# A change to a kernel

A Trainium2 kernel in raw Bass. Each change is traced through the code before it is run; then its result is given, and at the end why.

## The inputs

From the reference program:

~~~python
D_MODEL = 1024
BATCH = 1
SEQ = 512
DEPTH = 1
PLE_DIM = 256
NSA_HEADS = 8
NSA_GROUPS = 2
NSA_HPG = NSA_HEADS // NSA_GROUPS
HEAD_DIM = 64
CMP_LEN = 32
CMP_STRIDE = 16
CMP_HIDDEN = 256
SEL_LEN = 64
SEL_TOP = 16
WINDOW = 512
Q_BLOCK = 128
FORCE_SCORE = 1e4
CONV_CH = 512
CONV_WIDTH = 31
D_FF = 2816
FFN_CONV_WIDTH = 3
EPS = 1e-6
NEG = -1e30
NSA_Q = NSA_HEADS * HEAD_DIM
NSA_KV = 3 * 2 * NSA_GROUPS * HEAD_DIM
NSA_GATE = 3 * NSA_HEADS
CONV_IN = 2 * CONV_CH
MERGE = 2 * D_MODEL
N_IN = NSA_Q + NSA_KV + NSA_GATE + CONV_IN + MERGE
IN_SPLITS = (NSA_Q, NSA_Q + NSA_KV, NSA_Q + NSA_KV + NSA_GATE, NSA_Q + NSA_KV + NSA_GATE + CONV_IN)
DEPTH_2 = 2
N_MIXERS = 2
N_HEADS = 16
HEAD_DIM_2 = D_MODEL // N_HEADS
CONV_WIDTH_2 = 3
D_FF_2 = 4 * D_MODEL
N_ATTN = (DEPTH_2 + 1) // 2
N_CONV = DEPTH_2 // 2
RMS_EPS = 1e-6
NEG_INF = -1e30
_drawn_inputs = setup_inputs
def setup_inputs(seed=0):
    out = dict(first_inputs(seed))
    for name, value in second_inputs(seed + 1).items():
        if name != "x":
            out[name + "_2"] = value
    return out
def setup_inputs(seed=0):
    import zlib
    import numpy as np
    out = dict(_drawn_inputs(seed))
    spreads = {}
    factors = {'cmp_pos_k': 64.0,
     'cmp_pos_v': 8.0,
     'conv_b': 2.876,
     'conv_ln_b': 5.488,
     'b_conv_out': 3.117,
     'ffn_conv_b': 2.696,
     'g_ple': 5.619}
    for name, (base, spread) in spreads.items():
        noise = np.random.default_rng([zlib.crc32(name.encode()), seed]).standard_normal(out[name].shape)
        drawn = base * np.exp(spread * noise) if base else spread * noise
        out[name] = __import__('jax').numpy.asarray(drawn.astype(out[name].dtype))
    for name, factor in factors.items():
        out[name] = (out[name] * factor).astype(out[name].dtype)
    return out
~~~

## The kernel

This version passes the check below. Parts that the changes do not touch are left out, as marked.

~~~python
import math
from contextlib import ExitStack
import numpy as np
import concourse.bass as bass
from concourse import mybir
P = 128
S = 512
D = 1024
DC = D // P
HD = 64
NEG = -1e30
EPS = 1e-6
RAW = 3
RING = 3
ROT = 7
NB = 7
# ... lines 17 to 24 left out
QB = S // P
# ... lines 26 to 35 left out
def layout_units():
# ... lines 37 to 54 left out
    stage("forget", 1)
# ... lines 56 to 68 left out
    U = layout_units()
# ... lines 70 to 77 left out
    U = layout_units()
# ... lines 79 to 84 left out
def group_sizes():
    U = layout_units()
    sizes = {"cmp_in": 5, "w_out": 2, "ffn_up0": 4, "forget": 4, "fox_out": 2, "mlp1_up0": 5, "conv3": 5, "conv3_out": 3,
             "mlp2_up0": 5}
    return {**{U[stage]: n for stage, n in sizes.items()}, U["ple1"] + 2: 5, U["ple2"] + 2: 5}
def bank_table():
    U = layout_units()
    bank = {}
# ... lines 93 to 95 left out
        bank[glu_unit(t)] = (4, 5, 6, 0, 1, 2, 3, 0)[t]
    for n in range(4):
        bank[kv_unit(n)] = (1, 2, 3, 0)[n]
    bank[U["q0"]], bank[U["gates"]] = 2, 0
    for u in range(U["pairs"], U["mix"]):
        bank[u] = u % 2
# ... lines 102 to 105 left out
    for u in range(U["w_out"], U["forget"]):
# ... lines 107 to 109 left out
    bank.update(zip(range(U["forget"], U["fox"] + 3), (2, 4, 5, 6)))
    for u in range(U["fox"] + 3, U["fox_out"]):
        bank[u] = u % 2
# ... lines 113 to 117 left out
    before, holder = {}, {}
    for u in sorted(bank):
        before[u] = holder.get(bank[u])
# ... lines 121 to 139 left out
    for u0 in sorted(groups):
# ... lines 141 to 152 left out
def build(nc, x_in, p_in, weights, vectors, out):
    U = layout_units()
    GROUPS = group_sizes()
    BANK, BANK_BEFORE = bank_table()
    SLOT_DONE = slot_table(GROUPS)
    with ExitStack() as ctx:
# ... lines 159 to 170 left out
        xg_hi = sb("xg_hi", [P, DC, S], F32R)
        xg_lo = sb("xg_lo", [P, DC, S], F32R)
# ... lines 173 to 175 left out
        sq = sb("sq", [P, 2, S])
        sq_sum = sb("sq_sum", [P, 1, S])
# ... lines 178 to 187 left out
        mean_col = sb("mean_col", [P, 1])
# ... lines 189 to 271 left out
        ps = ctx.enter_context(nc.psum_tensor("ps", [P, 8, S], F32))
# ... lines 273 to 275 left out
        unit_done = sem("unit_done")
        group_used = sem("group_used")
        bank_free = sem("bank_free")
        vec_loaded, p_loaded, out_stored = (sem(n) for n in ("vec_loaded", "p_loaded", "out_stored"))
        x_loaded = [sem(f"x_loaded{c}") for c in range(len(X_PARTS))]
        first_loaded, first_hi, first_ready = sem("first_loaded"), sem("first_hi"), sem("first_ready")
        gain_loaded = sem("gain_loaded")
        c_pool, c_dve, c_act = sem("const_pool"), sem("const_dve"), sem("const_act")
        squared, summed = sem("squared"), sem("summed")
        ssq_done, rms_done, inv_done, bcast_done, r_done = (
            sem(f"norm_{n}") for n in ("ssq", "rms", "inverse", "broadcast", "r"))
        prep_hi, prep_lo = sem("prep_hi"), sem("prep_lo")
        post_t, post_x = sem("post_t"), sem("post_x")
        final_x = sem("final_x")
        def stage_sems(stage, *names):
            return {n: sem(f"{stage}_{n}") for n in names}
        s_glu = stage_sems("glu", "t", "sig", "pad")
        s_cmp = stage_sems("cmp", "dup", "blk", "hi", "lo", "gelu", "turned", "ghi", "glo", "out", "khi", "klo")
        s_kv = stage_sems("kv", "hi", "lo", "turned", "zero")
        s_gate = stage_sems("gate", "sig", "turned", "ready")
        s_mrg = stage_sems("merge", "sig", "conv")
        s_ln = stage_sems("ln", "sum", "mean", "cent", "sq", "acc", "var", "sd", "inv", "bc", "n", "act", "hi", "lo")
        s_mix = stage_sems("mix", "a", "b", "hi", "lo")
        att_names = ("scores", "peak", "exps", "inv", "probs", "turned", "hi", "lo", "pv", "ohi", "olo")
        A1 = stage_sems("nsa", *att_names, "q", "qhi")
        s_cs = stage_sems("cmp_att", "scores", "sub", "exp", "stat", "probs")
        A2 = stage_sems("fox", *att_names, "qk", "qkhi", "vturned", "vhi", "vlo", "crow")
        s_fg = stage_sems("forget", "dve", "act")
        s_ffn = stage_sems("ffn", "tap", "conv", "t2", "gelu", "h", "hhi", "t")
        s_mlp = stage_sems("mlp", "t", "r", "s", "hi")
        s_ple = stage_sems("ple", "phi", "plo", "epe", "e", "t", "sig", "g")
        s_c3 = stage_sems("c3", "t", "zz", "z2", "tap", "y", "hi")
        def vcol(name, i, n=1):
# ... lines 309 to 314 stand in the diff
        @block.sync
        def _(sp):
            def load(u):
                slot = u % RAW
                if u >= RAW:
                    sp.wait_ge(w_ready, u - RAW + 1)
                sp.dma_start(w_raw[:, slot:slot + 1, :].rearrange("p a n -> p (a n)"),
                             weights[ds(u, 1)].rearrange("a p n -> (a p) n")).then_inc(w_loaded[slot], 16)
            def load_x(c):
                a, b = X_PARTS[c]
                sp.dma_start(X[:, a:b, :], x_in[:, a:b, :]).then_inc(x_loaded[c], 16)
            load_x(0)
            sp.dma_start(w_raw[:, 0, UW // 2:UW], weights[0, :, UW // 2:UW]).then_inc(w_loaded[0], 16)
            load_x(1)
            load(1)
            load_x(2)
            load_x(3)
            load_x(4)
            sp.dma_start(vec[:, DC:NVEC], vectors[:, DC:NVEC]).then_inc(vec_loaded, 16)
            for u in range(2, U["end"]):
                load(u)
            for m in range(DC):
                sp.wait_ge(post_x, 5 * DC + m + 1)
                sp.dma_start(out[:, m:m + 1, :], X[:, m:m + 1, :]).then_inc(out_stored, 16)
            sp.wait_ge(out_stored, 16 * DC)
        @block.gpsimd
        def _(pool):
            pool.memset(ident[:], 0.0).then_inc(c_pool, 1)
            pool.memset(causal[:], 0.0).then_inc(c_pool, 1)
            pool.memset(cmask[:], 0.0).then_inc(c_pool, 1)
            pool.memset(valid[:], 1.0).then_inc(c_pool, 1)
# ... lines 346 to 371 left out
            def add_squares(n, m0, m1):
                for m in range(m0, m1):
                    pool.wait_ge(squared, DC * (n - 1) + m + 1)
                    if m > 1:
                        pool.wait_ge(summed, (DC - 1) * (n - 1) + m - 1)
                    pool.tensor_tensor(sq_sum[:], sq_sum[:], sq[:, m % 2:m % 2 + 1, :], ALU.add).then_inc(summed, 1)
# ... lines 378 to 383 left out
            for n, u0, embed in ((5, U["forget"], False), (7, U["mlp1_up0"], False), (9, U["ple1"] + 2, True),
# ... lines 385 to 394 left out
                add_squares(n, 4, 6)
                low(u + 1)
                add_squares(n, 6, DC)
                u += 2
            while u < U["end"]:
                low(u)
                u += 1
        @block.tensor
        def _(pe):
            def three(o, w, x, wl, xl, start, stop):
                pe.matmul(o, w, x, start=start, stop=False)
                pe.matmul(o, w, xl, start=False, stop=False)
                return pe.matmul(o, wl, x, start=False, stop=stop)
            def wblock(u, k):
                return w_hi[:, u % RING, k * P:(k + 1) * P], w_lo[:, u % RING, k * P:(k + 1) * P]
            def weights_here(u):
                pe.wait_ge(w_ready, u + 1)
            def bank_here(u):
                if BANK_BEFORE[u] is not None:
                    pe.wait_ge(bank_free, BANK_BEFORE[u] + 1)
            def part(u, k0, k1, xh=xg_hi, xl=xg_lo, n=DC, ready=None):
                if k0 == 0:
                    weights_here(u)
                    bank_here(u)
                for k in range(k0, k1):
                    if ready is not None:
                        ready(k)
                    wh, wl = wblock(u, k)
                    mm = three(ps[:, BANK[u], :], wh, xh[:, k, :], wl, xl[:, k, :], k == 0, k == n - 1)
                if k1 == n:
# ... lines 425 to 431 stand in the diff
                        ready(k)
                    for t in range(*(tiles or (0, size))):
                        u, pos = u0 + (k * size + t) // DC, (k * size + t) % DC
                        if u == 0 and pos == 0:
                            pe.wait_ge(first_ready, 1)
                        elif pos == (DC // 2 if u == 0 else 0):
                            weights_here(u)
                        if k == 0:
                            bank_here(u0 + t)
# ... lines 441 to 457 stand in the diff
                for tb in range(QB):
# ... lines 459 to 468 stand in the diff
            pe.wait_ge(c_dve, 4)
            for _ in range(EARLY_IDLE):
# ... lines 471 to 481 stand in the diff
                    pe.wait_ge(s_cmp["lo"], kv + 1)
                weights_here(uu)
                for c in range(4):
                    o = ps[0:2 * NC1, 4 + kv, 0:2 * P]
                    xh, xl = blk_hi[:, kv, 4 * i + c, :], blk_lo[:, kv, 4 * i + c, :]
                    wh, wl = (w[:, uu % RING, c * 2 * P:(c + 1) * 2 * P] for w in (w_hi, w_lo))
                    mm = three(o, xh, wh, xl, wl, i == 0 and c == 0, i == 3 and c == 3)
                mm.then_inc(unit_done, 1)
            def hidden_turn(kv):
                pe.wait_ge(s_cmp["gelu"], kv + 1)
                if kv:
                    pe.wait_ge(s_cmp["glo"], 1)
                for half in range(2):
                    mm = pe.transpose(ps[:, 6, kv * P + half * 64:kv * P + half * 64 + 2 * NC1], hid[:, kv, half * P:(half + 1) * P],
                                      ident[0:2 * NC1, 0:2 * NC1])
                mm.then_inc(s_cmp["turned"], 1)
            def values_turn(j):
                pe.wait_ge(bank_free, kv_unit(2 + j) + 1)
                if j:
                    pe.wait_ge(s_kv["lo"], 4)
                for tb in range(QB):
                    mm = pe.transpose(ps[:, 3, tb * P:(tb + 1) * P], T2[:, j, tb * P:(tb + 1) * P], ident[:])
                mm.then_inc(s_kv["turned"], 1)
            for t in range(1, 4):
                unit(glu_unit(t))
            for i in range(4):
                hidden(0, i)
                unit(glu_unit(4 + i))
            for n in range(4):
                hidden(1, n)
# ... lines 512 to 521 left out
            for half in range(2):
                wh, wl = wblock(uu, half)
                three(ps[:, 4, 0:2 * NC1], wh, hid_hi[:, 0, half, :], wl, hid_lo[:, 0, half, :], half == 0, half == 1)
            for half in range(2):
                cols = slice(2 * P + half * P, 2 * P + (half + 1) * P)
                mm = three(ps[0:2 * NC1, 5, 0:P], hid_hi[:, 1, half, :], w_hi[:, uu % RING, cols], hid_lo[:, 1, half, :],
# ... lines 528 to 530 left out
            def gates_turn():
                pe.wait_ge(s_gate["sig"], 1)
                for tb in range(QB):
                    mm = pe.transpose(ps[:, 4, tb * 32:(tb + 1) * 32], ln_sum[0:32, tb * P:(tb + 1) * P], ident[0:32, 0:32])
# ... lines 535 to 646 left out
            for tb in range(QB):
                mm = pe.matmul(ps[:, 3, tb:tb + 1], T[:, 1, tb * P:(tb + 1) * P], mean_ch[:, 0:1], start=True, stop=True)
            mm.then_inc(s_ln["var"], 1)
            fill(4)
            pe.wait_ge(s_ln["inv"], 1)
            for tb in range(QB):
                mm = pe.matmul(ps[:, 3, tb * P:(tb + 1) * P], rms_c[:, 1, tb:tb + 1].to_broadcast([P, P]), ident[:], start=True, stop=True)
            mm.then_inc(s_ln["bc"], 1)
            pe.wait_ge(A1["olo"], 4)
            def mix_nsa(u):
                weights_here(u)
                bank_here(u)
                for k in range(4):
                    wh, wl = wblock(u, k)
                    three(ps[:, BANK[u], :], wh, o_hi[:, k, :], wl, o_lo[:, k, :], k == 0, k == 3)
            def mix_conv(u):
                for k in range(4):
                    wh, wl = wblock(u, 4 + k)
                    mm = three(ps[:, MIX_CONV[BANK[u]], :], wh, xg_hi[:, k, :], wl, xg_lo[:, k, :], k == 0, k == 3)
                mm.then_inc(unit_done, 1)
            u0 = U["mix"]
            for u in range(u0, u0 + 3):
                mix_nsa(u)
            pe.wait_ge(s_ln["lo"], 4)
            for u in range(u0, u0 + 3):
                mix_conv(u)
            for u in range(u0 + 3, U["w_out"]):
                mix_nsa(u)
                mix_conv(u)
            def mixed_here(k):
                pe.wait_ge(s_mix["lo"], k + 1)
            u0 = U["w_out"]
            group(u0, 0, DC, y_hi, y_lo, mixed_here)
            for u in range(u0 + GROUPS[u0], U["ffn_up0"]):
                unit(u, y_hi, y_lo)
# ... lines 682 to 692 stand in the diff
                    for u in range(u0, u0 + 2 * FF1_PARTS[p]):
                        unit(u)
                else:
                    hidden0 = U[f"ffn_up{p}"]
                    def hidden_here(k, hidden0=hidden0):
                        pe.wait_ge(bank_free, hidden0 + 2 * k + 2)
                    for u in range(u0, u0 + DC):
                        unit(u, h_hi[:, p % 2], h_lo[:, p % 2], FF1_PARTS[p], hidden_here if u == u0 else None)
            def embed_tiles(n, t0, t1):
                for t in range(t0, t1):
                    uu, m, u = U[f"ple{n}"] + t // 4, t % 4, U[f"ple{n}"] + 2 + t % 4
                    if m == 0:
                        weights_here(uu)
                    if t < 4:
                        bank_here(u)
                    else:
                        pe.wait_ge(s_ple["e"], DC * n + t - 4 + 1)
                    for k in range(2):
                        wh, wl = wblock(uu, 2 * m + k)
                        mm = three(ps[:, BANK[u], :], wh, p_hi[:, k, :], wl, p_lo[:, k, :], k == 0, k == 1)
                    if m < 3:
                        mm.then_inc(s_ple["epe"], 1)
                    else:
                        mm.then_inc(unit_done, 1)
            pe.wait_ge(s_ple["plo"], 1)
            embed_tiles(0, 0, 3)
            norm_sums(3)
            embed_tiles(0, 3, 5)
            norm_spread(3)
            embed_tiles(0, 5, DC)
            pe.wait_ge(s_ple["e"], DC)
            pe.wait_ge(prep_lo, DC * 3)
            for u in range(U["ple0"] + 2, U["forget"]):
                unit(u)
            def idle(u0, n):
                for _ in range(n):
                    pe.matmul(ps[:, BANK[u0], :], ident_r[:], ident_r[:].unsqueeze(1).to_broadcast([P, QB, P]), start=True, stop=True)
            def between(n, u0):
                bank_here(u0)
                idle(u0, 8)
                norm_sums(n)
                idle(u0, 2)
# ... lines 735 to 741 stand in the diff
            def fill(n):
                for at in range(made[0], made[0] + n):
                    part(u0 + at // DC, at % DC, at % DC + 1)
                made[0] += n
            def fox_here(k):
                pe.wait_ge(A2["olo"], CREDIT + 2 * k + 2)
            def fill_out(k):
                group(U["fox_out"], k, k + 1, fo_hi, fo_lo, fox_here)
            fill(ahead)
            def fox_pair(p):
                par = p % 2
                q, k = (fq_hi[:, par, :], fq_lo[:, par, :]), (fk_hi[:, par, :], fk_lo[:, par, :])
                def scores(qi):
                    e, n = 8 * p + 2 * qi, (qi + 1) * P
                    pe.wait_ge(A2["exps"], e + 2)
                    qs = slice(qi * P, n)
                    for t, (a, b) in enumerate(((q[0][:, qs], k[0]), (q[0][:, qs], k[1]), (q[1][:, qs], k[0]), (ones_r, c_head))):
                        for hd in range(2):
                            rows = slice(hd * HD, (hd + 1) * HD)
                            pe.matmul(ps[:, 2 + hd, 0:n], a[rows, :], b[rows, 0:n], start=t == 0, stop=False)
                    for hd in range(2):
                        pe.matmul(ps[:, 2 + hd, qs], ident_r[:], causal_r[:], start=False, stop=True).then_inc(A2["scores"], 1)
                def v_turn():
                    pe.wait_ge(bank_free, u0 + 3 * p + 3)
                    pe.wait_ge(A2["lo"], CREDIT + 8 * p)
                    for tb in range(QB):
                        mm = pe.transpose(ps[:, 4, tb * P:(tb + 1) * P], fv[:, 0, tb * P:(tb + 1) * P], ident[:])
                    mm.then_inc(A2["vturned"], 1)
                def turn(hd, kb):
                    e = 8 * p + 4 * hd + kb
# ... lines 772 to 779 left out
                    pe.wait_ge(A2["lo"], 8 * p + 4 * hd + kb + 1 + CREDIT)
                    o = ps[:, 6 + hd, kb * P:S]
                    ph, pl = (t[:, kb % 2, kb * P:S] for t in (fpt_hi, fpt_lo))
                    pe.matmul(o, fv_hi[:, kb, :], ph, start=kb == 0, stop=False)
                    pe.matmul(o, fv_hi[:, kb, :], pl, start=False, stop=False)
                    pe.matmul(o, fv_lo[:, kb, :], ph, start=False, stop=kb == QB - 1).then_inc(A2["pv"], 1)
                def more(i):
                    if p < 7:
                        fill(FOX_FILL[p][i])
                    elif i < DC - 1:
                        fill_out(i)
                pe.wait_ge(bank_free, u0 + 3 * p + 2)
                pe.wait_ge(A2["crow"], p + 1)
                scores(0); more(0)
                scores(1); v_turn(); more(1)
                scores(2); more(2)
                scores(3); more(3)
                pe.wait_ge(A2["vlo"], p + 1)
                pe.wait_ge(A2["olo"], p * 2 + 1)
                turn(0, 0); turn(0, 1); more(4); pv(0, 0); turn(0, 2); more(5); pv(0, 1); turn(0, 3); more(6); pv(0, 2)
                turn(1, 0); pv(0, 3); turn(1, 1); more(7)
                pe.wait_ge(A2["olo"], p * 2 + 2)
                pv(1, 0); turn(1, 2); more(8); pv(1, 1); turn(1, 3); more(9); pv(1, 2); more(10); pv(1, 3); more(11)
            for p in range(8):
                fox_pair(p)
            u0 = U["fox_out"]
            group(u0, DC - 1, DC, fo_hi, fo_lo, fox_here)
            for u in range(u0 + GROUPS[u0], U["mlp1_up0"]):
                unit(u, fo_hi, fo_lo)
            between(6, U["mlp1_up0"])
            def mlp(n, norm_n, prep):
# ... lines 811 to 817 stand in the diff
                        for u in range(u0, u0 + DC):
                            unit(u)
                    else:
                        hidden0 = U[f"mlp{n}_up{p}"]
                        def hidden_here(k, hidden0=hidden0):
                            pe.wait_ge(bank_free, hidden0 + k + 1)
                        for u in range(u0, u0 + DC):
                            unit(u, h_hi[:, p % 2], h_lo[:, p % 2], DC, hidden_here if u == u0 else None)
            def embed_and_gate(n, norm_n, prep):
                pe.wait_ge(s_ple["plo"], n + 1)
                embed_tiles(n, 0, 2)
                norm_sums(norm_n)
                embed_tiles(n, 2, 3)
                norm_spread(norm_n)
                embed_tiles(n, 3, DC)
# ... lines 833 to 846 stand in the diff
                pe.wait_ge(bank_free, U["conv3"] + 3 * k + 3)
            u0 = U["conv3_out"]
            group(u0, 0, DC, cy_hi, cy_lo, gated_here)
            for u in range(u0 + GROUPS[u0], U["mlp2_up0"]):
                unit(u, cy_hi, cy_lo)
            between(12, U["mlp2_up0"])
            mlp(2, 13, 7)
            embed_and_gate(2, 14, 8)
            norm_sums(16)
            norm_spread(16)
        @block.vector
        def _(dve):
            def scaled(u, out, done=bank_free):
                dve.wait_ge(unit_done, u + 1)
                dve.tensor_tensor(out, ps[:, BANK[u]:BANK[u] + 1, :], R[:], ALU.mult).then_inc(done, 1)
            def bank(u):
                return ps[:, BANK[u]:BANK[u] + 1, :]
# ... lines 864 to 873 stand in the diff
                    dve.wait_ge(bcast_done, n - 1)
                dve.reciprocal(rms_c[:, 1, :], rms_c[:, 0, :]).then_inc(inv_done, 1)
            def prep_low(prep, m, g):
                dve.wait_ge(prep_hi, DC * prep + m + 1)
                dve.scalar_tensor_tensor(xg_lo[:, m:m + 1, :], X[:, m:m + 1, :], g, xg_hi[:, m:m + 1, :].bitcast(F32),
                                         ALU.mult, ALU.subtract).then_inc(prep_lo, 1)
            dve.memset(ones[:], 1.0).then_inc(c_dve, 1)
            dve.memset(mean_col[:], 1.0 / D).then_inc(c_dve, 1)
            dve.memset(mean_ch[:], 1.0 / (CT * P)).then_inc(c_dve, 1)
            dve.memset(eps_col[:], EPS).then_inc(c_dve, 1)
            for n, key in enumerate(("exps", "lo", "olo", "probs")):
                dve.memset(token[:, n + 1:n + 2], 0.0).then_inc(A2[key], CREDIT)
            dve.memset(token[:, 9:10], 0.0).then_inc(s_mrg["sig"], CREDIT)
            dve.wait_ge(c_dve, 1)
            for t in (vv_hi, vv_lo):
                for hd in range(2):
                    other = t[:, hd, :, :, (1 - hd) * HD:(2 - hd) * HD].rearrange("p a b c -> p (a b) c")
                    dve.tensor_scalar(other, ones[:, 0:HD].unsqueeze(1).to_broadcast([P, 2 * QB, HD]), 0.0, None,
                                      ALU.mult).then_inc(s_kv["zero"], 1)
            dve.memset(glu[:, :, 0:PAD], 0.0).then_inc(s_glu["pad"], 1)
            dve.wait_ge(gain_loaded, 16)
            dve.wait_ge(c_pool, 16)
            for m in range(DC):
                if m:
                    add_square(1, m)
                prep_low(0, m, vcol("g_mix", m))
            norm_inverse(1)
            dve.wait_ge(r_done, copies(1))
            dve.wait_ge(vec_loaded, 16)
            tapped = [0]
            def taps(count):
                for n in range(tapped[0], tapped[0] + count):
                    ct, k = divmod(n, CONV_TAPS)
                    acc, src, w = ps[:, NB, :], glu[:, ct, k:k + S], vcol("conv_w", n)
# ... lines 908 to 923 left out
            def blocks(kv, pos):
                for g in range(2):
                    src = kv_dup[:, 2 * kv + g, :].rearrange("p (c s) -> p s c", s=16)
                    for half in range(2):
                        o = blk[:, kv, 8 * half:8 * half + 8, g * NC1:(g + 1) * NC1]
                        at = VEC[pos] + 8 * half
# ... lines 930 to 952 left out
            for j in range(4):
                uu = U["cmp_in"] + j
                dve.wait_ge(unit_done, uu + 1)
                dve.tensor_tensor(kv_dup[0:HD, j, :], ps[0:HD, BANK[uu], :], R[0:HD, 0, :], ALU.mult).then_inc(s_cmp["dup"], 1)
                dve.tensor_tensor(kv_dup[HD:P, j, 0:S - 1], ps[HD:P, BANK[uu], 1:S], R[HD:P, 0, 1:S], ALU.mult).then_inc(bank_free, 1)
# ... lines 958 to 1011 left out
            def normalise(A, e, i, par, st, pr, qi, gate=None):
# ... lines 1013 to 1017 left out
                dve.tensor_scalar(row, row, st[:, 2, par, qi:qi + 1], gate, ALU.mult,
                                  ALU.bypass if gate is None else ALU.mult).then_inc(A["probs"], 1)
# ... lines 1020 to 1025 left out
            def head_normalise(A, s, qi, st, probs, gate=None):
# ... lines 1027 to 1029 left out
                for hd in range(2):
                    row = probs[:, hd, P_OFF[qi]:P_OFF[qi] + (qi + 1) * P]
                    dve.tensor_scalar(row, row, st[:, 2, hd, qi:qi + 1], None if gate is None else gate(hd), ALU.mult,
                                      ALU.bypass if gate is None else ALU.mult).then_inc(A["probs"], 1)
# ... lines 1034 to 1037 left out
            def nsa_evict(n):
                if counted[1] is not None:
# ... lines 1040 to 1088 left out
            def ln_squares(ct):
                dve.wait_ge(s_ln["sq"], ct + 1)
                if ct == 0:
                    dve.tensor_copy(T[:, 1, :], sq[:, 0, :]).then_inc(s_ln["acc"], 1)
                else:
                    dve.wait_ge(s_ln["acc"], ct)
                    dve.tensor_tensor(T[:, 1, :], T[:, 1, :], sq[:, ct % 2, :], ALU.add).then_inc(s_ln["acc"], 1)
            acc4 = [conv_acc[:, ct, :] for ct in range(CT)]
            for j in range(9):
                p, br, b = j // 2, j % 2, j - 1
                for i in range(QB):
                    if j < 8:
# ... lines 1101 to 1103 left out
                        if j == 0 and i == 0:
                            dve.wait_ge(s_gate["turned"], 1)
                            dve.tensor_copy(gates[:], ps[:, 4, 0:QB * 32].rearrange("p (a b) -> p a b", b=32)).then_inc(s_gate["ready"], 1)
                            dve.wait_ge(s_gate["ready"], 1)
# ... lines 1108 to 1140 left out
            for ct in range(CT):
# ... lines 1142 to 1144 left out
                if ct >= 1:
                    dve.wait_ge(s_ln["hi"], ct)
                    low(xg_lo[:, ct - 1, :], acc4[ct - 1], xg_hi[:, ct - 1, :], s_ln["lo"])
            dve.wait_ge(s_ln["hi"], CT)
            low(xg_lo[:, CT - 1, :], acc4[CT - 1], xg_hi[:, CT - 1, :], s_ln["lo"])
            def mix(m, sigmoids):
# ... lines 1151 to 1154 left out
                conv = ps[:, MIX_CONV[BANK[u]]:MIX_CONV[BANK[u]] + 1, :]
# ... lines 1156 to 1169 left out
            def into_norm(dst, u0, n, prep=None, gain=None):
                for m in range(DC):
# ... lines 1172 to 1174 left out
                    if prep is not None:
                        prep_low(prep, m, vcol(gain, m))
# ... lines 1177 to 1213 left out
            def ple_gate(n, norm_n, dst):
                dve.wait_ge(r_done, copies(norm_n))
# ... lines 1216 to 1219 left out
                def add(m):
                    if m:
                        add_square(norm_n + 1, m)
                gate(0)
                for m in range(DC):
# ... lines 1225 to 1230 left out
                    if dst is X:
# ... lines 1232 to 1246 left out
            def final(m):
                dve.scalar_tensor_tensor(X[:, m:m + 1, :], X[:, m:m + 1, :], vcol("g_final", m), ps[:, NB:NB + 1, :],
# ... lines 1249 to 1271 left out
            uu = U["forget"]
            dve.wait_ge(unit_done, uu + 1)
            f0, f1, f2, f3 = (logf[:, n, :] for n in range(4))
            dve.tensor_tensor(f0, ps[:, BANK[uu], :], R[:, 0, :], ALU.mult).then_inc(bank_free, 1)
# ... lines 1276 to 1311 left out
                        peak(A2, e0 + 2 * qi + hd, hd, fstat, qi, 2 + hd)
                def nrm(qi):
                    for hd in range(2):
                        e = e0 + 2 * qi + hd
                        normalise(A2, e, e, hd, fstat, fprob[:, hd, :], qi)
                def lo(hd, kb):
                    split_turned(A2, e0 + 4 * hd + kb, kb % 2, (fpt_hi, fpt_lo), kb)
                def out_low(hd):
                    rows = slice(hd * HD, (hd + 1) * HD)
                    dve.wait_ge(A2["ohi"], 2 * p + hd + 1)
                    low(fo_lo[rows, p:p + 1, :], ps[rows, 6 + hd:7 + hd, :], fo_hi[rows, p:p + 1, :], A2["olo"])
                def evict(i):
                    fox_evict(p, i)
                mx(0); nrm(0); evict(0)
                mx(1); nrm(1)
                dve.wait_ge(A2["vhi"], p + 1)
                low(fv_lo[:], ps[:, 4, :].rearrange("p (a b) -> p a b", b=P), fv_hi[:], A2["vlo"])
                evict(1)
                mx(2); nrm(2); evict(2)
                mx(3); nrm(3)
                if p < 7:
                    head_rows(p + 1)
                evict(3)
                lo(0, 0); lo(0, 1); evict(4); lo(0, 2); evict(5); lo(0, 3); evict(6); lo(1, 0); out_low(0); lo(1, 1); evict(7)
                lo(1, 2); evict(8); lo(1, 3); evict(9); evict(10); out_low(1); evict(11)
            evicted = 3 * DC + FOX_AHEAD
            while counted[0] < evicted // DC:
                fox_scaled(counted[0])
                counted[0] += 1
            for p in range(8):
                fox_pair(p)
            def branch_out(u0, n):
                for m in range(DC):
                    dve.wait_ge(unit_done, u0 + m + 1)
                    if m:
                        add_square(n, m)
                    else:
                        dve.wait_ge(squared, DC * (n - 1) + 1)
                    copy_to(M, m, u0 + m)
            def post(k, n, layer, which, after, prep=None):
                norm_inverse(n)
                dve.wait_ge(bcast_done, n)
                def branch(m):
                    dve.scalar_tensor_tensor(after[m % 2], M[:, m:m + 1, :], norm2_col(layer, which, m), ps[:, NB:NB + 1, :],
                                             ALU.mult, ALU.mult).then_inc(post_t, 1)
                def add(m):
                    dve.wait_ge(post_t, DC * k + m + 1)
                    dve.tensor_tensor(X[:, m:m + 1, :], X[:, m:m + 1, :], after[m % 2], ALU.add).then_inc(post_x, 1)
                for m in range(DC):
                    branch(m)
                    if prep is not None and m > 1:
                        prep_low(prep[0], m - 2, norm2_col(prep[1], prep[2], m - 2))
                    add(m)
                if prep is not None:
                    for m in (DC - 2, DC - 1):
                        prep_low(prep[0], m, norm2_col(prep[1], prep[2], m))
                    norm_inverse(n + 1)
                    dve.wait_ge(r_done, copies(n + 1))
            def two_banks(u0):
                u = u0 + GROUPS[u0]
                return bank(u), bank(u + 1)
            def mlp(k):
                for kind, p in ffn_order(len(FF2_PARTS)):
                    u0 = U[f"mlp{k + 1}_{kind}{p}"]
                    if kind == "up":
                        for m in range(DC):
                            u, t, n = u0 + m, bank(u0 + m), 32 * k + 8 * p + m
                            scaled(u, t, s_mlp["t"])
                            dve.wait_ge(s_mlp["r"], n + 1)
                            dve.tensor_tensor(t, T2[:, m % 2:m % 2 + 1, :], t, ALU.mult).then_inc(s_mlp["s"], 1)
                            dve.wait_ge(s_mlp["hi"], n + 1)
                            low(h_lo[:, p % 2, m:m + 1, :], t, h_hi[:, p % 2, m:m + 1, :], bank_free)
# ... lines 1384 to 1409 left out
                dve.scalar_tensor_tensor(y[:, :, 1:S], c[:, :, 0:S - 1], vcol("conv3_w", m + DC), y[:, :, 1:S],
                                         ALU.mult, ALU.add).then_inc(s_c3["tap"], 1)
                dve.wait_ge(s_c3["tap"], m * 2 + 1)
                dve.scalar_tensor_tensor(y[:, :, 2:S], c[:, :, 0:S - 2], vcol("conv3_w", m), y[:, :, 2:S],
                                         ALU.mult, ALU.add).then_inc(s_c3["tap"], 1)
                dve.wait_ge(s_c3["tap"], m * 2 + 2)
                dve.tensor_tensor(b, y, b, ALU.mult).then_inc(s_c3["y"], 1)
                dve.wait_ge(s_c3["hi"], m + 1)
                dve.tensor_tensor(cy_lo[:, m:m + 1, :], b, cy_hi[:, m:m + 1, :].bitcast(F32), ALU.subtract).then_inc(bank_free, 3)
            branch_out(U["conv3_out"], 12)
            post(3, 12, 1, 1, two_banks(U["mlp2_up0"]), (7, 1, 2))
            mlp(1)
            skip_embedding(2)
            post(4, 14, 1, 3, two_banks(U["ple2"] + 2), (8, 1, 4))
            ple_gate(2, 15, M)
            post(5, 16, 1, 5, (ps[:, 0:1, :], ps[:, 1:2, :]))
        @block.scalar
        def _(act):
            def copy_hi(out, x, done, scale=1.0):
                act.activation(out, x, ACT.Copy, scale=scale).then_inc(done, 1)
            split = [0]
            def highs(n):
                for u in range(split[0], min(n, U["end"])):
                    if u >= RING:
                        name, count = SLOT_DONE[u - RING]
                        act.wait_ge(group_used if name == "group_used" else unit_done, count)
                    act.wait_ge(w_loaded[u % RAW], 16 * (u // RAW + 1))
                    act.activation(w_hi[:, u % RING, :], w_raw[:, u % RAW, :], ACT.Copy).then_inc(w_hi_ready, 1)
                split[0] = max(split[0], min(n, U["end"]))
            def bank(u):
                return ps[:, BANK[u]:BANK[u] + 1, :]
# ... lines 1441 to 1446 stand in the diff
            def square(n, m):
                if m > 2:
                    act.wait_ge(summed, (DC - 1) * (n - 1) + m - 2)
                act.activation(sq_sum[:] if m == 0 else sq[:, m % 2:m % 2 + 1, :], X[:, m:m + 1, :], ACT.Square).then_inc(squared, 1)
            def prep_high(m, g):
                act.activation(xg_hi[:, m:m + 1, :], X[:, m:m + 1, :], ACT.Copy, scale=g).then_inc(prep_hi, 1)
            def norm_root(n):
                act.wait_ge(ssq_done, n)
                act.activation(rms_c[:, 0, :], ps[:, NB, 0:QB], ACT.Sqrt, bias=eps_col[:]).then_inc(rms_done, 1)
            def norm_copy(n):
                act.wait_ge(bcast_done, n)
                act.activation(R[:, 0, :], ps[:, NB, :], ACT.Copy).then_inc(r_done, 1)
            act.dma_start(vec[:, 0:DC], vectors[:, 0:DC]).then_inc(gain_loaded, 16)
            act.dma_start(w_raw[:, 0, 0:UW // 2], weights[0, :, 0:UW // 2]).then_inc(first_loaded, 16)
            act.wait_ge(c_dve, 4)
            act.activation(token[:, 13:14], eps_col[:], ACT.Copy).then_inc(c_act, 1)
            act.wait_ge(gain_loaded, 16)
            for m in range(DC):
                act.wait_ge(x_loaded[[a <= m < b for a, b in X_PARTS].index(True)], 16)
                prep_high(m, vcol("g_mix", m))
                if m == 0:
                    for half in range(2):
                        cols = slice(half * UW // 2, (half + 1) * UW // 2)
                        act.wait_ge(first_loaded if half == 0 else w_loaded[0], 16)
                        act.activation(w_hi[:, 0, cols], w_raw[:, 0, cols], ACT.Copy).then_inc(first_hi if half == 0 else w_hi_ready, 1)
                    split[0] = 1
                square_in_bank(1, X[:, m:m + 1, :], m)
                if m in (1, 4):
                    highs(m // 3 + 2)
            act.wait_ge(vec_loaded, 16)
# ... lines 1477 to 1581 left out
            def merge_sigmoid(m):
                tiles = merge[:, m:m + 4, :]
                act.activation(tiles, tiles, ACT.Sigmoid).then_inc(s_mrg["sig"], 1)
            for j in range(9):
                p, br, b = j // 2, j % 2, j - 1
                for i in range(QB):
# ... lines 1588 to 1600 left out
                    if j == 8 and i < 2:
                        for ct in (2 * i, 2 * i + 1):
# ... lines 1603 to 1605 left out
                            act.activation(sq[:, ct % 2, :], conv_acc[:, ct, :], ACT.Square).then_inc(s_ln["sq"], 1)
# ... lines 1607 to 1614 left out
            for ct in range(CT):
# ... lines 1616 to 1618 left out
                copy_hi(xg_hi[:, ct, :], conv_acc[:, ct, :], s_ln["hi"])
# ... lines 1620 to 1628 left out
            def into_norm(src, u0, n, gain=None):
                for m in range(DC):
                    taken(u0 + m)
                    if gain is not None:
# ... lines 1633 to 1688 left out
            def ple_gate(n, norm_n, src):
# ... lines 1690 to 1696 left out
                for m in range(DC):
# ... lines 1698 to 1702 left out
                    square_in_bank(norm_n + 1, src[:, m:m + 1, :], m)
# ... lines 1704 to 1722 left out
            before_group(5, U["forget"], lambda m: norm2_col(0, 0, m), lambda m: act.wait_ge(final_x, m + 1))
            highs(U["forget"] + 1 + RING)
# ... lines 1725 to 1731 left out
            taken(U["forget"])
# ... lines 1733 to 1774 left out
            def post(k, n, u0, layer, which, embed=None):
                def made(m):
                    act.wait_ge(post_x, DC * k + m + 1)
                    if embed is not None and m < 4:
                        embed_tiles(embed, *((3, 5), (5, 7), (7, 8), (8, 8))[m])
                        highs(u0 + (1, 2, 2, 3)[m])
                if embed is not None:
                    embed_tiles(embed, 0, 2)
                norm_root(n)
                if embed is not None:
# ... lines 1785 to 1832 left out
def _pack(w, rows=None, cols=None):
    w = w if cols is None else w[:, cols]
# ... lines 1835 to 1838 left out
def _weights(a):
    U = layout_units()
# ... lines 1841 to 1879 left out
    add("forget", _pack(gate))
# ... lines 1881 to 1893 left out
    for u0, n in group_sizes().items():
        w[u0:u0 + n] = w[u0:u0 + n].reshape(n, P, DC, P).transpose(2, 0, 1, 3).reshape(n, DC, P, P).transpose(0, 2, 1, 3).reshape(n, P, UW)
    return w
def _vectors(a):
# ... lines 1898 to 1900 left out
    def tiles(x):
        return x.reshape(-1, P).T
    for name, key in (("g_mix", "g_mix"), ("g_ffn", "g_ffn"), ("g_ple", "g_ple"), ("g_final", "g_final"), ("norm2", "norm_g_2"),
                      ("conv_b", "conv_b"), ("ln_g", "conv_ln_g"), ("ln_b", "conv_ln_b"), ("b_conv_out", "b_conv_out"),
                      ("ffn_w", "ffn_conv_w"), ("ffn_b", "ffn_conv_b"), ("conv3_w", "conv_w_2")):
        put(name, tiles(a[key]))
# ... lines 1907 to 1932 left out
~~~

## The check

Each version is built for the chip and then run in the instruction-level simulator with its race detector on. The run must end, and the outputs must be finite and agree with the reference within bounds. A version can fail by a data race, a semaphore race, a deadlock, NaN or inf, wrong values, a read of memory that it has not written, or a refusal by the build. The simulator fills memory that was never written with NaN and refuses most reads of bytes that still belong to an earlier tile. The race detector takes semaphore waits and drains, with what follows from them, as order. Queue order serves between TensorE's matmuls and transposes, except in the row-tile case below; on another engine it does not order a compute instruction's write after an earlier compute instruction's read, whatever the distance. It also counts as data races, when nothing orders them, two engines on one PSUM bank and 32-partition quadrant, reads included; two matmuls from different row tiles of one tiling mode into one bank and quadrant; and two Pool instructions in which different Q7 cores both read or both write the same 16 partitions, the cores being counted from each operand's start partition. A wait on an engine's compute instruction covers its earlier compute instructions. Most reads of SBUF or PSUM bytes last written under another tensor's name are refused, padding included.

## Change 1, to the kernel above

~~~diff
--- before.py
+++ after.py
@@ -309,6 +309,8 @@
             return vec[:, ds(i + VEC[name], n)]
         def norm2_col(layer, which, i):
             return vec[:, ds(i + (VEC["norm2"] + (layer * 6 + which) * DC), 1)]
+        def in_two_parts(n):
+            return n >= 4 and n % 2 == 0
         def copies(n):
             return n if n <= 3 else (n + 3) // 2
         block = ctx.enter_context(nc.Block())
@@ -425,7 +427,7 @@
                     mm.then_inc(unit_done, 1)
             def unit(u, xh=xg_hi, xl=xg_lo, n=DC, ready=None):
                 part(u, 0, n, xh, xl, n, ready)
-            def group(u0, k0, k1, xh=xg_hi, xl=xg_lo, ready=None, tiles=None, tile_here=None):
+            def group(u0, k0, k1, xh=xg_hi, xl=xg_lo, ready=None, ready_low=None, tiles=None, tile_here=None):
                 size = GROUPS[u0]
                 for k in range(k0, k1):
                     if ready is not None:
@@ -441,17 +443,31 @@
                             if tile_here is not None:
                                 tile_here(t)
                         wh, wl = wblock(u, pos)
-                        mm = three(ps[:, BANK[u0 + t], :], wh, xh[:, k, :], wl, xl[:, k, :], k == 0, k == DC - 1)
+                        pe.matmul(ps[:, BANK[u0 + t], :], wh, xh[:, k, :], start=k == 0, stop=False)
+                        pe.matmul(ps[:, BANK[u0 + t], :], wl, xh[:, k, :], start=False, stop=False)
+                    if ready_low is not None:
+                        ready_low(k)
+                    for t in range(*(tiles or (0, size))):
+                        u, pos = u0 + (k * size + t) // DC, (k * size + t) % DC
+                        wh, wl = wblock(u, pos)
+                        mm = pe.matmul(ps[:, BANK[u0 + t], :], wh, xl[:, k, :], start=False, stop=k == DC - 1)
                         if k == DC - 1:
                             mm.then_inc(unit_done, 1)
                         elif pos == DC - 1:
                             mm.then_inc(group_used, 1)
             def prepared(prep):
-                return lambda k: pe.wait_ge(prep_lo, DC * prep + k + 1)
+                return {"ready": lambda k: pe.wait_ge(prep_hi, DC * prep + k + 1),
+                        "ready_low": lambda k: pe.wait_ge(prep_lo, DC * prep + k + 1)}
             def norm_sums(n):
                 pe.wait_ge(summed, (DC - 1) * n)
+                two = in_two_parts(n)
                 for tb in range(QB):
-                    mm = pe.matmul(ps[:, NB, tb:tb + 1], sq_sum[:, 0, tb * P:(tb + 1) * P], mean_col[:], start=True, stop=True)
+                    mm = pe.matmul(ps[:, NB, tb:tb + 1], sq_sum[:, 0, tb * P:(tb + 1) * P], mean_col[:],
+                                   start=tb == 0 or not two, stop=not two)
+                if two:
+                    pe.wait_ge(squared, DC * n)
+                    for tb in range(QB):
+                        mm = pe.matmul(ps[:, NB, tb:tb + 1], sq[:, 0, tb * P:(tb + 1) * P], mean_col[:], start=False, stop=tb == QB - 1)
                 mm.then_inc(ssq_done, 1)
             def norm_spread(n):
                 pe.wait_ge(inv_done, n)
@@ -459,10 +475,10 @@
                     mm = pe.matmul(ps[:, NB, tb * P:(tb + 1) * P], rms_c[:, 1, tb:tb + 1].to_broadcast([P, P]), ident[:],
                                    start=True, stop=True)
                 mm.then_inc(bcast_done, 1)
-            def group_and_norm(u0, n, ready, tile_here=None):
+            def group_and_norm(u0, n, prep, tile_here=None):
                 size = GROUPS[u0]
-                group(u0, 0, DC - 1, ready=ready, tile_here=tile_here)
-                group(u0, DC - 1, DC, ready=ready, tiles=(0, size - 3))
+                group(u0, 0, DC - 1, **prepared(prep), tile_here=tile_here)
+                group(u0, DC - 1, DC, **prepared(prep), tiles=(0, size - 3))
                 norm_sums(n)
                 group(u0, DC - 1, DC, tiles=(size - 3, size))
                 norm_spread(n)
@@ -471,11 +487,11 @@
                 pe.matmul(ps[:, 0, 0:P], ones[:], ones[:], start=True, stop=True)
             pe.wait_ge(c_pool, 16)
             u0 = U["cmp_in"]
-            group(u0, 0, 5, ready=prepared(0))
+            group(u0, 0, 5, **prepared(0))
             norm_sums(1)
-            group(u0, 5, 7, ready=prepared(0))
+            group(u0, 5, 7, **prepared(0))
             norm_spread(1)
-            group(u0, 7, DC, ready=prepared(0))
+            group(u0, 7, DC, **prepared(0))
             def hidden(kv, i):
                 uu = hidden_unit(kv, i)
                 if i == 0:
@@ -682,11 +698,11 @@
             for kind, p in ffn_order(len(FF1_PARTS)):
                 u0 = U[f"ffn_{kind}{p}"]
                 if kind == "up" and p == 0:
-                    group(u0, 0, 3, ready=prepared(1))
+                    group(u0, 0, 3, **prepared(1))
                     norm_sums(2)
-                    group(u0, 3, 5, ready=prepared(1))
+                    group(u0, 3, 5, **prepared(1))
                     norm_spread(2)
-                    group(u0, 5, DC, ready=prepared(1))
+                    group(u0, 5, DC, **prepared(1))
                     for u in range(u0 + GROUPS[u0], u0 + 2 * FF1_PARTS[0]):
                         unit(u)
                 elif kind == "up":
@@ -735,7 +751,7 @@
                 norm_spread(n)
                 idle(u0, 12)
             between(4, U["forget"])
-            group_and_norm(U["forget"], 5, prepared(3))
+            group_and_norm(U["forget"], 5, 3)
             u0 = U["fox"]
             ahead = FOX_AHEAD
             made = [3 * DC]
@@ -811,7 +827,7 @@
                 for kind, p in ffn_order(len(FF2_PARTS)):
                     u0 = U[f"mlp{n}_{kind}{p}"]
                     if kind == "up" and p == 0:
-                        group_and_norm(u0, norm_n, prepared(prep))
+                        group_and_norm(u0, norm_n, prep)
                         for u in range(u0 + GROUPS[u0], u0 + DC):
                             unit(u)
                     elif kind == "up":
@@ -833,14 +849,14 @@
                 u0 = U[f"ple{n}"] + 2
                 def tile_here(t):
                     pe.wait_ge(s_ple["e"], DC * n + min(4 + t, DC - 1) + 1)
-                group_and_norm(u0, norm_n + 1, prepared(prep), tile_here)
+                group_and_norm(u0, norm_n + 1, prep, tile_here)
                 for u in range(u0 + GROUPS[u0], u0 + DC):
                     unit(u)
             mlp(1, 7, 4)
             embed_and_gate(1, 8, 5)
             between(10, U["conv3"])
             u0 = U["conv3"]
-            group_and_norm(u0, 11, prepared(6))
+            group_and_norm(u0, 11, 6)
             for u in range(u0 + GROUPS[u0], U["conv3_out"]):
                 unit(u)
             def gated_here(k):
@@ -864,10 +880,12 @@
             def low(out, x, hi, done):
                 dve.tensor_tensor(out, x, hi.bitcast(F32), ALU.subtract).then_inc(done, 1)
             def add_square(n, m):
+                if m == DC - 1 and in_two_parts(n):
+                    return
                 dve.wait_ge(squared, DC * (n - 1) + m + 1)
                 if m > 1:
                     dve.wait_ge(summed, (DC - 1) * (n - 1) + m - 1)
-                dve.tensor_tensor(sq_sum[:], sq_sum[:], ps[:, NB:NB + 1, :], ALU.add).then_inc(summed, 1)
+                dve.tensor_tensor(sq_sum[:], sq_sum[:], ps[:, NB:NB + 1, :], ALU.add).then_inc(summed, 2 if m == DC - 2 and in_two_parts(n) else 1)
             def norm_inverse(n):
                 dve.wait_ge(rms_done, n)
                 if n > 1:
@@ -1441,6 +1459,9 @@
             def taken(u):
                 act.wait_ge(bank_free, u + 1)
             def square_in_bank(n, x, m):
+                if m == DC - 1 and in_two_parts(n):
+                    act.activation(sq[:, 0:1, :], x, ACT.Square).then_inc(squared, 1)
+                    return
                 if m > 1:
                     act.wait_ge(summed, (DC - 1) * (n - 1) + m - 1)
                 act.activation(sq_sum[:] if m == 0 else ps[:, NB:NB + 1, :], x, ACT.Square).then_inc(squared, 1)
~~~

### Trace

**Step 1. The hunks in order.**
- `in_two_parts(n)`: true for n = 4, 6, ..., 16.
- `group`: new keyword `ready_low`. Each k now runs `wh·xh` and `wl·xh` over all tiles, then the low wait, then `wh·xl` over all tiles. Touches the group banks, `w_hi`/`w_lo` slots, `group_used`, `unit_done`.
- `prepared`: returns two waits, on `prep_hi` and `prep_lo`.
- `norm_sums`: for even n ≥ 4, four more matmuls reading `sq[:, 0]` into bank NB = 7, after a wait on `squared`.
- `group_and_norm` and its callers: pass the prep number instead of a lambda.
- `add_square` (Vector): returns at once for m = 7 of an even norm; the m = 6 add increments `summed` by 2.
- `square_in_bank` (Scalar): m = 7 of an even norm goes to `sq[:, 0:1, :]` without a wait on `summed`.

**Step 2. Weight slots in the split group.** Does the first loop ask for a unit whose slot only the second loop frees? With size 5, k = 0 uses positions 0-4 of the first unit. k = 1 uses 5, 6, 7 of it and 0, 1 of the next. k = 4 covers 20-24, crossing at t = 4. k = 7 covers 35-39 of the fifth unit. One k touches at most units u and u+1. Unit u+1 needs the slot of u-2 (RING = 3), which was released in an earlier k or, for the units before u0, before the group. `group_used` still fires at pos 7, in the second loop, after all reads of that unit. With size 4 the crossings fall between k's. No cycle arises.

**Step 3. Accumulation in the group.** The first matmul of a tile has `start=k == 0`, and the last, at k = 7 in the second loop, has `stop`. Each tile has its own bank, so interleaving tiles clears no other group's bits. The tail call `tiles=(size - 3, size)` has no waits, but the preceding k = 7 call already made both. For size 4 it covers tiles 1-3 at positions 5-7, and the slot's pos 0 was awaited at k = 6. Callers passing `mixed_here` or `fox_here` positionally still bind to `ready`.

**Step 4. Earlier read of `xg_hi`.** Is `prep_hi` the right count? `prep_high` increments it once per m, and `prep_low` itself waits `prep_hi >= DC * prep + m + 1`. So the tensor engine reads tile k after its write; Vector reads the same SBUF tile, and two reads do not conflict. `xl` is read only after `prep_lo`.

**Step 5. `summed` arithmetic.** For n = 6 the base is 35. Adds m = 1..5 bring 40, and m = 6 with +2 brings 42 = 7·6. `norm_sums(6)` waits 42, so the count per norm remains seven. The m = 6 wait needs 35 + 5 = 40, which m = 5 gives. Odd norms through Pool are unchanged.

**Step 6. Bank 7 in `norm_sums`.** For an even norm, tb = 0 starts and tb = 1..3 do not; the start clears the bank's bits, so the other columns are overwritten, as the Trainium skill's PSUM page states. The second four matmuls add. Vector's last read of bank 7 is the m = 6 add, covered by `summed`. Scalar's last write of it was read by that add. The result is squares 0-6 plus square 7: the right sum.

**Step 7. Lifetime of `sq[:, 0]`.** Could Pool still be reading it from norm 5? Scalar at n = 6, m = 6 waits `summed >= 40`, beyond norm 5's 35, so Pool's adds are finished. Could `square(7, 2)`, which has no wait, overwrite it before the tensor engine reads it? `norm_root(6)` waits `ssq_done >= 6` earlier on Scalar, and that increment follows the reads. Both directions are ordered.

**Step 8. What the removed wait in `add_square` also did.** In `branch_out`:

`dve.wait_ge(unit_done, u0 + m + 1)`; `if m: add_square(n, m)`; `else: dve.wait_ge(squared, DC * (n - 1) + 1)`; `copy_to(M, m, u0 + m)`.

The m = 0 branch waits on `squared` though nothing is added there. What is that for? Vector copies tile m into M only after Scalar has squared tile m. So Scalar cannot be squaring M's tile m: it would not be written yet, and the passing code would read stale data or hang. Scalar's source must be the output bank of unit u0 + m. Its calling line is left out, but this order leaves no other printed source. The wait therefore separates two engines' reads of one bank.

**Step 9. Run it for n = 6, `fox_out`.**
- m = 0: the explicit wait `squared >= 41`, then the copy.
- m = 3: `add_square` waits `squared >= 44`, then the copy.
- m = 6: waits `squared >= 47`, then the copy.
- m = 7: `add_square(6, 7)` returns at `if m == DC - 1 and in_two_parts(n)`. Vector has only `unit_done >= u0 + 8` before `copy_to(M, 7, u0 + 7)`.

Scalar's m = 7 square reads that bank after the same unit and increments `squared` to 48. Only the tensor engine waits for 48 here, in `norm_sums`. Nothing printed orders the Scalar read with the Vector copy; both become ready on the same unit. The PSUM page counts a Scalar read with a Vector read on one bank and quadrant as a collision, and the check counts reads too.

**Step 10. Can `copy_to` hold the order?** Its body is left out. The separate wait at m = 0 would be pointless if it waited on `squared` itself. Scalar cannot wait for the copy either, since for m < 7 Vector waits for Scalar first. The copy can be seen as the bank's release.

**Step 11. Other even norms.** Norm 12 calls `branch_out(U["conv3_out"], 12)` with the same gap. The `ple_gate` bodies are partly left out, so norms 4, 10 and 16 stay open.

**Step 12. Weighing.** Group order, counts, sums and `sq` lifetime close. The lost wait at m = 7 leaves Scalar and Vector reading one PSUM bank unordered, first visible at norm 6. Values would probably be right in the simulator, and no wait is left unsatisfied. The forecast is a data race by PSUM bank conflict.

Verdict before the run: it fails with a data race (chance of passing: 8 in 100).

### Result

The version failed with a data race.

~~~text
PsumBankConflict: PSUM bank conflict (core 0): DVE READ(ps) and the earlier Activation READ(ps) both use PSUM bank 0, partitions 0-31, and nothing orders them: the earlier instruction is Activation instruction #706 and engine DVE is only synchronized with Activation instructions through #704.
Prior Instruction I-18030 : ACT Activation wait:S[unit_done]>=173 out=[dt.float32@sq_set:[[1024, 128], [1, 512]]] in=[dt.float32@ps_set:[[4096, 128], [1, 512]], 0, 1, 0] func=ActivationFunctionType.Square  update:S[squared]++1
Current Instruction I-15392 : DVE TensorCopy wait:S[unit_done]>=173 out=[dt.float32@mixed_set+3584:[[4096, 128], [1, 512]]] in=[dt.float32@ps_set:[[4096, 128], [1, 512]]]  update:S[bank_free]++1
~~~

## Trying a fix

Steps 8 and 9 found it: the Activation Square #706 and the DVE TensorCopy to `mixed_set+3584`, tile 7 of `M`, wait only for `unit_done` 173, and DVE knows Activation through #704. Waiting before the early return in `add_square` restores order at norms 6 and 12 alike.

~~~diff
--- before.py
+++ after.py
@@ -881,7 +881,7 @@
                 dve.tensor_tensor(out, x, hi.bitcast(F32), ALU.subtract).then_inc(done, 1)
             def add_square(n, m):
+                dve.wait_ge(squared, DC * (n - 1) + m + 1)
                 if m == DC - 1 and in_two_parts(n):
                     return
-                dve.wait_ge(squared, DC * (n - 1) + m + 1)
                 if m > 1:
                     dve.wait_ge(summed, (DC - 1) * (n - 1) + m - 1)
~~~

For m = 7 Vector again waits for `squared` 8n before the copy, so Scalar's read precedes it and the later `bank_free`. The kernel before the change had this wait at the same place, and Scalar's square now waits for less, so no cycle arises. `summed` still gains seven per norm. The remaining risk is a second fault hidden behind the first, in the left-out bodies or the earlier group start. Chance of passing: 85 in 100.

The patched version passed the check.

The run confirms that the wait ahead of the early return orders the `branch_out` copies, on the simulator and not on a chip. The patch cures the fault and keeps the split sum. It gives up Vector's freedom to pass m = 7 before Scalar's square. `ple_gate` also calls `add_square`, so the wait returns there as well. No other printed place needs mending.

## Why change 1 failed

The rule is in the check and in the Trainium skill's PSUM page: two engines on one bank and quadrant collide, reads included. The page measured a ScalarE read against a VectorE read as raising `PSUM_COLLISION` and mostly returning wrong data. A chip would therefore be harmed whenever the two reads overlap, which their shared release makes likely (not run). Before the change, the wait on `squared` in `add_square` protected tile 7.

The trace in hindsight. The forecast was right, by the real cause. Steps 8 and 9 decided it, and both hold. Recounted for norm 6: 41, 44, 47 and 48 for `squared`, 35, 40 and 42 for `summed`; all hold.

Steps 8 and 10 inferred Scalar's call and the body of `copy_to` from left-out lines; the message confirms the PSUM source and that the copy increments `bank_free`. Step 7 rests partly on Scalar's left-out order. The release of the bank named in step 10 follows the square in the patched version, since the copy now does. Step 11's doubt on norms 4, 10 and 16 is removed rather than answered: the patched version gives them back the wait that they had before the change, so its pass does not show whether they could do without it. Step 11 passes over norms 8 and 14, which are even too and are summed in `embed_and_gate`. Vector's adds for them are in left-out lines; if they run through `branch_out`, they had the same gap, and the patched `add_square` closes it there as well.

To carry over. When a helper gains an early return, list every wait it made and ask what the caller's next instruction took from it. Here a wait for an addition also kept two engines' reads of one PSUM bank apart.
